# A change to a kernel

A Trainium2 kernel in raw Bass. Each change is traced through the code before it is run; then its result is given, and at the end why.

## The inputs

From the reference program:

~~~python
D_MODEL = 1024
BATCH = 1
SEQ = 1024
DEPTH = 1
D_MIX = 2 * D_MODEL
GLA_HEADS = 4
GLA_DV = D_MIX // 2
GLA_DK = GLA_DV // 2
GLA_HEAD_K = GLA_DK // GLA_HEADS
GLA_HEAD_V = GLA_DV // GLA_HEADS
GLA_GATE_RANK = 16
GLA_GATE_TAU = 16.0
GLA_CHUNK = 64
SSD_DINNER = D_MIX - GLA_DV
SSD_HEADDIM = 64
SSD_HEADS = SSD_DINNER // SSD_HEADDIM
SSD_GROUPS = 2
SSD_HPG = SSD_HEADS // SSD_GROUPS
SSD_STATE = 64
SSD_CONV = 4
SSD_CHUNK = 64
SSD_CONV_DIM = SSD_DINNER + 2 * SSD_GROUPS * SSD_STATE
IN_SIZES = (GLA_DK, GLA_DK, GLA_DV, GLA_DV, GLA_GATE_RANK, SSD_DINNER, SSD_CONV_DIM, SSD_HEADS)
D_IN_PROJ = GLA_DK * 2 + GLA_DV * 2 + GLA_GATE_RANK + SSD_DINNER + SSD_CONV_DIM + SSD_HEADS
MEM_LEN = 256
MEM_HEADS = 4
MEM_HEAD_DIM = D_MODEL // MEM_HEADS
PEER_HEADS = 8
PEER_N_KEYS = 128
PEER_EXPERTS = PEER_N_KEYS * PEER_N_KEYS
PEER_KEY_DIM = 128
PEER_HALF = PEER_KEY_DIM // 2
PEER_TOPK = 16
PEER_BLOCK = 64
DEEPNORM_ALPHA = (2.0 * DEPTH) ** 0.25
LN_EPS = 1e-5
~~~

The reference program's inputs, by name, type and shape:

~~~text
x: float32 [1, 1024, 1024]
mem: float32 [1, 256, 1024]
w_in: float32 [1, 1024, 5408]
gla_wg2: float32 [1, 16, 512]
gla_bg: float32 [1, 512]
gla_norm_g: float32 [1, 256]
ssd_conv_w: float32 [1, 4, 1280]
ssd_conv_b: float32 [1, 1280]
ssd_dt_bias: float32 [1, 16]
ssd_a_log: float32 [1, 16]
ssd_d: float32 [1, 16]
ssd_norm_g: float32 [1, 1024]
w_out: float32 [1, 2048, 1024]
ln1_g: float32 [1, 1024]
ln1_b: float32 [1, 1024]
ca_wq: float32 [1, 1024, 1024]
ca_wk: float32 [1, 1024, 1024]
ca_wv: float32 [1, 1024, 1024]
ca_wo: float32 [1, 1024, 1024]
ln2_g: float32 [1, 1024]
ln2_b: float32 [1, 1024]
peer_wq: float32 [1, 1024, 1024]
peer_keys: float32 [1, 2, 128, 64]
peer_u: float32 [1, 16384, 1024]
peer_v: float32 [1, 16384, 1024]
ln3_g: float32 [1, 1024]
ln3_b: float32 [1, 1024]
~~~

## The kernel

This version passes the check below. Parts that the changes do not touch are left out, as marked.

~~~python
from contextlib import ExitStack
import math
import concourse.bass as bass
from concourse import mybir
F32 = mybir.dt.float32
F32R = mybir.dt.float32r
U32 = mybir.dt.uint32
BF16 = mybir.dt.bfloat16
ALU = mybir.AluOpType
ACT = mybir.ActivationFunctionType
AX = mybir.AxisListType.X
P = 128
SEQ = 1024
D = 1024
TILES = SEQ // P
# ... lines 16 to 19 left out
PHEADS = 8
NKEYS = 128
TOPK = 16
PICKS = PHEADS * TOPK
LAG = TOPK + 4
U_RING = 5
V_RING = 8
QUAD = 32
# ... lines 28 to 74 left out
def allocators(nc, ctx):
    def sb(name, shape, dt):
        return ctx.enter_context(nc.sbuf_tensor(name, shape, dt))
    def psum(name, shape, dt):
        return ctx.enter_context(nc.psum_tensor(name, shape, dt))
# ... lines 80 to 84 left out
def rounded(nc, name, shape):
    with nc.sbuf_tensor(name, shape, F32R) as twin:
# ... lines 87 to 96 left out
def memory_views(shared):
    arena, arena2 = shared["arena"], shared["arena2"]
    split = "p (k n) -> p k n"
    return dict(mem_sb=arena[:, 0:KC * MEM].rearrange(split, k=KC),
# ... lines 101 to 103 left out
                h1=arena[:, 9 * D:10 * D])
def project_inputs(nc, a, scanT_dram, nat_dram, scalars, shared):
    with ExitStack() as ctx:
# ... lines 107 to 163 left out
        with nc.Block() as block:
# ... lines 165 to 220 left out
            def _(pool):
                def split_tr(i, j):
# ... lines 223 to 230 left out
                    pool.tensor_tensor(w_tr_l[j][:, :, :], w_tr[j][:, :, :], w_tr_h[j][:, :, :].bitcast(F32),
                                       ALU.subtract).then_inc(tr_split, 1)
                def split_nat(kind, half):
# ... lines 234 to 241 left out
                    pool.tensor_tensor(w_nat_l[half][:, :, :], w_nat[:, :, :], w_nat_h[half][:, :, :].bitcast(F32),
                                       ALU.subtract).then_inc(nat_split, 1)
# ... lines 244 to 247 left out
                pool.tensor_tensor(w_low_l, w_low[:, :, :], w_low_h.bitcast(F32), ALU.subtract).then_inc(w_low_split, 1)
# ... lines 249 to 253 left out
                for b in range(NTR - 4, NTR):
# ... lines 255 to 258 left out
                    else:
                        last = pool.tensor_tensor(w_nat_l[0][:, ks, :], w_nat[:, ks, :],
                                                  w_nat_h[0][:, ks, :].bitcast(F32), ALU.subtract)
# ... lines 262 to 270 left out
            def _(pe):
                def product(to, stationary, moving, early=False):
                    terms = ((0, 0), (0, 1), (1, 0))
                    for k in range(KC):
                        if early:
                            pe.wait_ge(x_split, 2 * (k + 1))
                        for n, (p, q) in enumerate(terms):
# ... lines 278 to 418 left out
            def _(dve):
# ... lines 420 to 422 left out
                for k in range(KC):
# ... lines 424 to 426 left out
                    dve.tensor_tensor(x_l[:, k, :], x_raw[k], x_h[:, k, :].bitcast(F32),
                                      ALU.subtract).then_inc(x_split, 1)
# ... lines 429 to 432 left out
                def per_head(row):
                    return row.unsqueeze(1).to_broadcast([P, TILES, HEADS_SSD])
                dve.tensor_tensor(dt_tmp[:, 0, :].rearrange(z3, h=HEADS_SSD),
                                  dt_ps[:, 0:TILES * HEADS_SSD].rearrange(z3, h=HEADS_SSD),
                                  per_head(small_rows[:, 0, :]), ALU.add).then_inc(dt_biased, 1)
# ... lines 438 to 443 left out
                dve.scalar_tensor_tensor(dt_tmp[:, 2, :], dt_tmp[:, 0, :], 0.0, dt_tmp[:, 1, :], ALU.max,
                                         ALU.add).then_inc(dve_step, 1)
# ... lines 446 to 449 left out
                dve.scalar_tensor_tensor(a_all[:, :].rearrange(z3, h=HEADS_SSD), dt3, -1.0,
                                         per_head(a_neg[:, :]), ALU.mult, ALU.mult).then_inc(a_ready, 1)
                dve.wait_ge(a_ready, 1)
                dve.tensor_copy(scalars[:, :, 0, :], a_all[:, :].rearrange(z3, h=HEADS_SSD))
                def gate(g):
# ... lines 455 to 458 left out
                    dve.tensor_scalar(t, low_ps[:, :], small_cols[:, g:g + 1], 0.0, ALU.add, ALU.min).then_inc(gate_min, 1)
                    dve.wait_ge(gate_min, g + 1)
                    dve.wait_ge(gate_log, g + 1)
                    dve.tensor_tensor(t, t, conv[g % 2][:, :], ALU.subtract).then_inc(gate_read, 1)
                    dve.wait_ge(gate_read, g + 1)
                    dve.tensor_tensor_scan(t, carry, t, 0.0, ALU.mult, ALU.add).then_inc(gate_sum, 1)
# ... lines 465 to 468 left out
                dve.tensor_scalar(scalars[:, :, 2, :], cs, -1.0, None, ALU.mult)
# ... lines 470 to 472 left out
                dve.tensor_tensor(scalars[:, :, 4, :], scalars[:, :, 5, :], cs, ALU.subtract).then_inc(cs_exp_in, 1)
# ... lines 474 to 476 left out
                dve.tensor_tensor(scalars[:, :, 4, :], scalars[:, :, 4, :], scalars[:, :, 1, :],
                                  ALU.mult)
                dve.wait_ge(staged, NG + NQK)
                for b in range(XBC_BLOCKS):
# ... lines 481 to 484 left out
                    dve.tensor_scalar(conv[j][:, :], padded[j][:, 0:SEQ], taps[:, CONV * b:CONV * b + 1],
                                      small_cols[:, GLA_BLOCKS + CONV * XBC_BLOCKS + b:GLA_BLOCKS + CONV * XBC_BLOCKS + b + 1],
                                      ALU.mult, ALU.add).then_inc(dve_step, 1)
                    for tap in range(1, CONV):
                        dve.wait_ge(dve_step, 3 + 3 * b + tap)
                        last = dve.scalar_tensor_tensor(conv[j][:, :], padded[j][:, tap:tap + SEQ],
                                                        taps[:, CONV * b + tap:CONV * b + tap + 1],
                                                        conv[j][:, :], ALU.mult, ALU.add)
# ... lines 493 to 501 left out
def mix_tokens(nc, a, scanT_dram, nat_dram, scalars, h1_dram, shared):
    with ExitStack() as ctx:
# ... lines 504 to 581 left out
        with nc.Block() as block:
            @block.sync
            def _(sp):
                def load_qkb(t):
                    for w, b0 in enumerate((0, GLA_BLOCKS, 2 * GLA_BLOCKS + XBC_BLOCKS)):
# ... lines 587 to 644 left out
                sp.dma_start(views["h1"], h1_dram[0]).then_inc(shared["h1_loaded"], 16)
# ... lines 646 to 657 left out
            def _(pe):
# ... lines 659 to 678 left out
                def decays(t, s, g):
                    part = f"CS{g}"
                    for c in range(2):
                        pe.matmul(place[part][:, c * 512:(c + 1) * 512], ident16[:, :],
                                  future16[:, :].unsqueeze(1).to_broadcast([P, 4, P]),
                                  start=True, stop=False, skip_group_check=True)
                        for q in range(4):
                            h = 8 * g + 4 * c + q
                            last = pe.matmul(place[part][:, c * 512 + q * P:c * 512 + (q + 1) * P],
                                             scal[:, s, 0, h:h + 1].to_broadcast([P, P]), tri[:, :],
# ... lines 689 to 900 left out
            def _(dve):
# ... lines 902 to 908 left out
                def exponents(t):
                    dve.wait_ge(qkb_loaded, 48 * (t + 1))
                    for lv in range(LEVELS):
                        b, e = pairs(qkb[:, 2, :], lv), pairs(expo[:, lv, :], lv)
                        m = 1 << lv
                        ref = b[:, :, 0, m - 1:m].to_broadcast([P, GLA_BLOCKS * P // (2 * m), m])
                        dve.tensor_tensor(e[:, :, 0, :], ref, b[:, :, 0, :], ALU.subtract)
                        dve.tensor_tensor(e[:, :, 1, :], b[:, :, 1, :], ref, ALU.subtract)
                    b = qkb[:, 2, :].rearrange("p (h u) -> p h u", u=P)
                    dve.tensor_tensor(exp_end[:, :].rearrange("p (h u) -> p h u", u=P),
                                      b[:, :, P - 1:P].to_broadcast([P, GLA_BLOCKS, P]), b,
                                      ALU.subtract).then_inc(expo_in, 1)
                def level_operands(t):
# ... lines 922 to 924 left out
                    for lv in range(LEVELS):
                        e = pairs(expo[:, lv, :], lv)
                        dve.tensor_tensor(pairs(q_lv[:, lv, :], lv)[:, :, 1, :], pairs(qkb[:, 0, :], lv)[:, :, 1, :],
                                          e[:, :, 1, :], ALU.mult)
                        dve.tensor_tensor(pairs(k_lv[:, lv, :], lv)[:, :, 0, :], pairs(qkb[:, 1, :], lv)[:, :, 0, :],
                                          e[:, :, 0, :], ALU.mult)
                    dve.tensor_tensor(q_in[:, :], qkb[:, 0, :], exp_b[:, :], ALU.mult)
                    dve.tensor_tensor(k_end[:, :], qkb[:, 1, :], exp_end[:, :], ALU.mult).then_inc(levels_ready, 1)
                def norm_first(t):
                    dve.wait_ge(made["OUT"], t)
                    dve.wait_ge(x_loaded, 16 * t)
                    dve.scalar_tensor_tensor(x_in[:, :], x_in[:, :], ALPHA, place["OUT"][:, :], ALU.mult,
                                             ALU.add).then_inc(read["OUT"], 1)
# ... lines 938 to 944 left out
                def norm_second(t):
# ... lines 946 to 949 left out
                    dve.tensor_scalar(x_in[:, :], x_in[:, :], moments[:, 0:1], lstd[:, 1:2], ALU.subtract,
                                      ALU.mult).then_inc(norm_step, 1)
                    dve.wait_ge(norm_step, at + 2)
                    dve.tensor_tensor(x_in[:, :], x_in[:, :], ln[:, 0, :], ALU.mult).then_inc(norm_step, 1)
                    dve.wait_ge(norm_step, at + 3)
                    dve.tensor_tensor(x_in[:, :], x_in[:, :], ln[:, 1, :], ALU.add).then_inc(h1_ready, 1)
                def body(t, s):
                    done = [0]
                    def link(ins):
                        done[0] += 1
                        ins.then_inc(dve_step, 1)
                        dve.wait_ge(dve_step, MIX_STEPS * t + done[0])
                    def heads(x, w):
                        return x.rearrange("p (h w) -> p h w", w=w)
                    def each(kind, width, rows=slice(0, P), hs=slice(0, HEADS_SSD)):
                        n = rows.stop - rows.start
                        return scal[rows, s, kind, hs].unsqueeze(2).to_broadcast([n, hs.stop - hs.start, width])
# ... lines 967 to 972 left out
                    dve.tensor_tensor(heads(xdt[:, :], 64), heads(xs[:, :], 64), each(1, 64), ALU.mult)
                    dve.tensor_tensor(heads(xend[:, :], 64), heads(xs[:, :], 64), each(4, 64), ALU.mult)
                    for h in range(GLA_BLOCKS):
                        dve.wait_ge(made[f"L{h}"], t + 1)
                        dve.tensor_tensor(masked[:, :], place[f"L{h}"][:, :],
                                          level_mask[:, :, :].rearrange("p l u -> p (l u)"),
                                          ALU.mult).then_inc(read[f"L{h}"], 1)
                        dve.wait_ge(read[f"L{h}"], t + 1)
                        dve.tensor_reduce(att[:, h, :], masked[:, :].rearrange("p (l u) -> p u l", u=P),
                                          AX, ALU.add).then_inc(att_ready, 1)
                        dve.wait_ge(att_ready, GLA_BLOCKS * t + h + 1)
                    dve.tensor_tensor(heads(skip[:, :], 64), heads(xs[:, :], 64),
                                      d_row[:, :].unsqueeze(2).to_broadcast([P, HEADS_SSD, 64]),
                                      ALU.mult).then_inc(skip_ready, 1)
                    if not final(t):
                        exponents(t + 1)
                    for g in (1, 0):
                        dve.wait_ge(read[f"CS{g}"], t + 1)
                        part = decay[:, 8 * g:8 * g + 8, :]
                        last = dve.tensor_tensor(part, part, place["CB"][:, g * 512:g * 512 + P].unsqueeze(1)
                                                 .to_broadcast([P, 8, P]), ALU.mult)
                    last.then_inc(decay_ready, 1)
                    dve.wait_ge(o_root, t + 1)
                    link(dve.reciprocal(ms[:, 2, 0:4], ms[:, 1, 0:4]))
                    dve.wait_ge(gate_loaded, 32 * (t + 1))
                    for h in range(GLA_BLOCKS):
                        e = slice(h * 256, (h + 1) * 256)
                        last = dve.scalar_tensor_tensor(o_sb[:, e], place["O"][:, e], ms[:, 2, h:h + 1],
                                                        gate_in[:, 0, e], ALU.mult, ALU.mult)
# ... lines 1002 to 1005 left out
                    for h in range(GLA_BLOCKS):
                        e = slice(h * 256, (h + 1) * 256)
                        last = dve.scalar_tensor_tensor(state[:, e], state[:, e], b_last[:, s, h:h + 1],
                                                        place["SN"][:, e], ALU.mult, ALU.add)
# ... lines 1010 to 1015 left out
                    dve.tensor_tensor(heads(y_sb[:, :], 64), heads(place["YO"][:, :], 64), each(3, 64),
                                      ALU.mult).then_inc(read["YO"], 1)
                    dve.wait_ge(read["YO"], t + 1)
                    dve.tensor_tensor(y_sb[:, :], y_sb[:, :], place["YD"][:, :], ALU.add).then_inc(read["YD"], 1)
                    dve.wait_ge(read["YD"], t + 1)
                    dve.tensor_tensor(y_sb[:, :], y_sb[:, :], gate_in[:, 1, :], ALU.mult).then_inc(y_gated, 1)
# ... lines 1022 to 1025 left out
                    for g, rows in enumerate(sides):
                        last = dve.tensor_tensor(heads(hstate[rows, :], 64), heads(hstate[rows, :], 64),
                                                 each(5, 64, rows, slice(8 * g, 8 * g + 8)), ALU.mult)
                    link(last)
                    for g, rows in enumerate(sides):
                        last = dve.tensor_tensor(hstate[rows, :], hstate[rows, :],
                                                 place["HN"][rows, g * 512:(g + 1) * 512], ALU.add)
# ... lines 1033 to 1036 left out
                    link(dve.reciprocal(ms[:, 2, 4:6], ms[:, 1, 4:6]))
                    for g in range(2):
                        e = slice(g * 512, (g + 1) * 512)
                        last = dve.tensor_scalar(y_sb[:, e], y_sb[:, e], ms[:, 2, 4 + g:5 + g], None, ALU.mult)
# ... lines 1041 to 1051 left out
def retrieval_constants(nc, sb, sem):
    return dict(pwq_r=rounded(nc, "pwq_rounded", [P, KC * D]), pwq=sb("pwq", [P, KC, D], F32), keys=sb("keys", [P, NKEYS], F32),
                iota=sb("iota3", [P, NKEYS + TOPK], F32), ln2_r=rounded(nc, "ln2_rounded", [P, 2, D]),
                ln=sb("ln_rows3", [P, 4, D], F32), consts_loaded=sem("consts3_loaded"), pwq_loaded=sem("pwq_loaded"))
def attend_and_retrieve(nc, a, h1_dram, h2_dram, out, shared, kept):
    with ExitStack() as ctx:
# ... lines 1058 to 1064 left out
        u_ring, work, h1, spread_w, vals = carved(shared["arena"], (U_RING * D, 4 * D, D, V_RING * QUAD, 2 * PHEADS * TOPK))
        u_ring = u_ring.rearrange("p (s n) -> p s n", s=U_RING)
        spread_w = spread_w.rearrange("p (s n) -> p s n", s=V_RING)
        vals = vals.rearrange("p (h k) -> p h k", k=TOPK)
        work_r = carved(shared["arena_r"], (U_RING * D, 4 * D))[1]
        v_ring, best = carved(shared["arena2"], (V_RING * D, PHEADS * TOPK))
        v_ring = v_ring.rearrange("p (s n) -> p s n", s=V_RING)
        best = best.rearrange("p (h k) -> p h k", k=TOPK)
        mem_scores_w, mem_values_w = tables[:, 0], tables[:, 1]
        iota16 = iota[:, 0:TOPK]
        row_first = iota[:, NKEYS:NKEYS + TOPK]
# ... lines 1076 to 1082 left out
        pre2 = h1[:, :]
# ... lines 1084 to 1087 left out
        act_u = sb("act_u", [P, 2, TOPK], F32)
        gelu_v = sb("gelu_v", [P, 2, TOPK], F32)
        w_v = sb("w_v", [P, 2, TOPK], F32)
        vidx = sb("vidx", [P, 2 * PHEADS, TOPK], U32)
        bidx = sb("bidx", [P, PHEADS, TOPK], U32)
        vidx_f = vidx[:, :, :].bitcast(F32)
        place_half = (vals[:, PHEADS:2 * PHEADS, :].rearrange("p h k -> p (h k)"), best[:, :, :].rearrange("p h k -> p (h k)"))
        gexp = bidx[:, :, :].bitcast(F32)
        gsum = sb("gsum", [P, PHEADS], F32)
        ginv = sb("ginv", [P, PHEADS], F32)
# ... lines 1098 to 1123 left out
        picksT = h1[:, 0:3 * DT].rearrange("p (w t) -> p w t", w=3)
# ... lines 1125 to 1163 left out
        gate_logits, gate_exp = sem("gate_logits"), sem("gate_exp")
# ... lines 1165 to 1167 left out
        front_step, pick_step = sem("front_step"), sem("pick_step")
# ... lines 1169 to 1205 left out
        with nc.Block() as block:
            @block.sync
            def _(sp):
                def next_h1(f):
# ... lines 1210 to 1213 left out
                    sp.dma_start(h1[:, :], h1_dram[f]).then_inc(h1_loaded, 16)
# ... lines 1215 to 1282 left out
            def _(pool):
                def gather_u(t, s, n):
                    g = PICKS * t + n
                    if t == 0 and n in (0, FIRST_HEADS * TOPK):
# ... lines 1287 to 1294 left out
                def gather_v(t, s, n):
                    g = PICKS * t + n
                    if t == 0 and n in (0, FIRST_HEADS * TOPK):
# ... lines 1298 to 1315 left out
            def _(pe):
# ... lines 1317 to 1337 left out
                def front(f, s, n):
                    if n == 0:
# ... lines 1340 to 1342 left out
                        to_T(h1).then_inc(h1T_made, 1)
# ... lines 1344 to 1384 left out
                    if 53 <= n < 55:
# ... lines 1386 to 1390 left out
                        for r in range(8 * q, 8 * q + 8):
                            half, h = r // PHEADS, r % PHEADS
# ... lines 1393 to 1397 left out
                def turn_dense():
                    pe.wait_ge(dense_loaded, 16)
                    pe.wait_ge(keyscores_ready, TILES)
                    for e, to in enumerate((small[:, :], wide[:, 0:D])):
# ... lines 1402 to 1406 left out
                    for w, kind in enumerate((idx_v, gates_v, idx)):
# ... lines 1408 to 1437 left out
                def dense_v(i):
# ... lines 1439 to 1442 left out
                    for e in range(DENSE):
                        mine = slice(e * P, (e + 1) * P)
                        w_h, w_l = wT_h[:, i % WEIGHED, mine], wT_l[:, i % HALF_KEYS, mine]
                        for n, (w, v) in enumerate(((w_h, vb_h[:, i % 2, :]), (w_h, vb_l[:, i % STREAM, :]),
# ... lines 1447 to 1514 left out
            def _(act):
                def gelus(t, h):
                    act.wait_ge(dot_done, PICKS * t + TOPK * (h + 1))
                    if PHEADS * t + h >= 2:
                        act.wait_ge(w_ready, PHEADS * t + h - 1)
# ... lines 1520 to 1526 left out
                def spread(t, s, n):
                    h, j = n // TOPK, n % TOPK
                    if j == 0:
                        act.wait_ge(w_ready, PHEADS * t + h + 1)
# ... lines 1531 to 1537 left out
                def front(f, s, n):
# ... lines 1539 to 1570 left out
                    if n == 56:
# ... lines 1572 to 1574 left out
                        for c, half in enumerate((wide[:, 0:D], small[:, :])):
# ... lines 1576 to 1600 left out
                def turned_dense():
                    act.wait_ge(dense_turned, 1)
                    for e, source in enumerate((small[:, :], wide[:, 0:D])):
# ... lines 1604 to 1663 left out
                def body(t, s):
                    for n in range(PICKS):
                        if n % TOPK == 0 and n > 0:
                            gelus(t, n // TOPK - 1)
                        elif n == 0 and t > 0:
                            gelus(t - 1, PHEADS - 1)
# ... lines 1670 to 1675 left out
                        if t == 0 and n == 34:
                            gate_exps(range(FIRST_HEADS, PHEADS), 2)
# ... lines 1678 to 1680 left out
                        for f, c in chunks_at(slot):
                            if c == 33:
                                gate_exps(range(PHEADS), f + 2)
# ... lines 1684 to 1692 left out
                def last(t, s):
                    gelus(t - 1, PHEADS - 1)
# ... lines 1695 to 1699 left out
            def _(dve):
                def dot(t, s, n):
# ... lines 1702 to 1709 left out
                    dve.tensor_tensor_reduce(out=row, in0=row, in1=against, scale=1.0, scalar=0.0,
                                             op0=ALU.mult, op1=ALU.add,
                                             accum_out=act_u[:, (n // TOPK) % 2, n % TOPK:n % TOPK + 1]
                                             ).then_inc(dot_done, 1)
                def weigh(t, s, h):
                    dve.wait_ge(gelu_done, PHEADS * t + h + 1)
                    if h == 0 or (t == 0 and h == FIRST_HEADS):
                        dve.wait_ge(gates_ready, 1 if t + h == 0 else t + 2 if h == 0 else 2)
                    if PHEADS * t + h >= 2:
                        dve.wait_ge(diag_ready, PICKS * t + TOPK * (h - 1))
                    dve.tensor_tensor(w_v[:, h % 2, :], gelu_v[:, h % 2, :], gates_v[:, t % KEPT, h * TOPK:(h + 1) * TOPK],
                                      ALU.mult).then_inc(w_ready, 1)
                def norm_stats(x, which, step, at):
                    for c in range(2):
                        last = dve.bn_stats(stats[:, which, c, :], x[:, c * 512:(c + 1) * 512])
                    last.then_inc(step, 1)
                    dve.wait_ge(step, at)
                    return dve.bn_aggr(moments[:, which, :], stats[:, which, :, :].rearrange("p c s -> p (c s)"))
                def norm_apply(to, x, which, step, at):
                    dve.reciprocal(rstd[:, which:which + 1], std[:, which:which + 1]).then_inc(step, 1)
                    dve.wait_ge(step, at)
                    dve.tensor_scalar(x, x, moments[:, which, 0:1], rstd[:, which:which + 1],
                                      ALU.subtract, ALU.mult).then_inc(step, 1)
                    dve.wait_ge(step, at + 1)
                    dve.tensor_tensor(x, x, ln[:, 2 * which, :], ALU.mult).then_inc(step, 1)
                    dve.wait_ge(step, at + 2)
                    return dve.tensor_tensor(to, x, ln[:, 2 * which + 1, :], ALU.add)
                def norm3_a(turn, y3, total, done, count):
                    at = TAIL_STEPS * (turn - 1)
                    dve.wait_ge(done, count)
                    dve.scalar_tensor_tensor(y3, y3, ALPHA, total, ALU.mult, ALU.add).then_inc(acc_copied, 1)
                    dve.wait_ge(acc_copied, turn)
                    norm_stats(y3, 1, tail_step, at + 1).then_inc(var3_ready, 1)
                def norm3_b(turn, y3):
                    at = TAIL_STEPS * (turn - 1)
                    dve.wait_ge(std3_ready, turn)
                    norm_apply(y3, y3, 1, tail_step, at + 2).then_inc(y3_ready, 1)
                done = {front_step: 0, pick_step: 0}
                def link(ins, step):
                    done[step] += 1
                    ins.then_inc(step, 1)
                    dve.wait_ge(step, done[step])
                def front(f, s, n):
                    if n == 13:
                        dve.wait_ge(att_made, f + 1)
                        link(dve.tensor_reduce(rowmax[:, :], wide[:, 0:D].rearrange("p (h m) -> p h m", m=MEM),
                                               AX, ALU.max), front_step)
                        dve.tensor_scalar(negmax[:, :], rowmax[:, :], -MEM_SCALE, None,
                                          ALU.mult).then_inc(negmax_ready, 1)
                    if n == 16:
                        dve.wait_ge(probs_exp, f + 1)
                        dve.reciprocal(pinv[:, :], psums[:, :]).then_inc(pinv_ready, 1)
                    if n == 31:
                        dve.wait_ge(ca_made, f + 1)
                        link(dve.scalar_tensor_tensor(pre2, h1[:, :], ALPHA, wide[:, 0:D], ALU.mult,
                                                      ALU.add), front_step)
                        norm_stats(pre2, 0, front_step, done[front_step] + 1).then_inc(var2_ready, 1)
                        done[front_step] += 1
                    if n == 34:
                        dve.wait_ge(std2_ready, f + 1)
                        link(dve.reciprocal(rstd[:, 0:1], std[:, 0:1]), front_step)
                        link(dve.tensor_scalar(pre2, pre2, moments[:, 0, 0:1], rstd[:, 0:1], ALU.subtract,
                                               ALU.mult), front_step)
                    if n == 35:
                        link(dve.tensor_tensor(pre2, pre2, ln[:, 0, :], ALU.mult), front_step)
                    if n == 36:
                        dve.tensor_tensor(h2[:, 0, :] if f == 0 else pre2, pre2, ln[:, 1, :],
                                          ALU.add).then_inc(h2_ready, 1)
                def regroup(to, source):
                    for r in range(SIDE):
                        for c in range(SIDE):
                            last = dve.tensor_copy(
                                to[r * QUAD:(r + 1) * QUAD, :].rearrange("p (b c) -> p b c", c=SIDE)[:, :, c],
                                source[c * QUAD:(c + 1) * QUAD, :].rearrange("p (b r) -> p b r", r=SIDE)[:, :, r])
                    return last
                def top_picks(f, c, hs, turn):
                    G, h0, h1 = len(hs), hs[0], hs[-1] + 1
                    picks = slice(h0 * TOPK, h1 * TOPK)
                    where = v_ring[:, V_RING - 1, :] if f == 0 and h0 == 0 else scores
                    size = G * TOPK * TOPK
                    rows = [half * PHEADS + h for half in range(2) for h in hs]
                    quarter = rows[c % 4 * len(rows) // 4:(c % 4 + 1) * len(rows) // 4]
                    side = (c - 21) % 2
# ... lines 1793 to 1798 stand in the diff
                        return where[:, g * CELLS:(g + 1) * CELLS]
                    if 0 <= c < 4:
                        if c == 0:
                            dve.wait_ge(keyscores_ready, f + 1)
                        for q in quarter:
                            last = dve.max(vals[:, q, 0:8], raw(q))
                        if c == 3:
                            link(last, pick_step)
                    if 4 <= c < 8:
                        for q in quarter:
                            last = dve.max_index(vidx[:, q, 0:8], vals[:, q, 0:8], raw(q))
                        if c == 7:
                            link(last, pick_step)
                    if 8 <= c < 12:
                        for q in quarter:
                            last = dve.match_replace(raw(q), vals[:, q, 0:8], raw(q), LEAST)
                        if c == 11:
                            link(last, pick_step)
                    if 12 <= c < 16:
                        for q in quarter:
                            last = dve.max(vals[:, q, 8:16], raw(q))
                        if c == 15:
                            link(last, pick_step)
                    if 16 <= c < 20:
                        for q in quarter:
                            last = dve.max_index(vidx[:, q, 8:16], vals[:, q, 8:16], raw(q))
                        if c == 19:
                            link(last, pick_step)
                    if c == 20:
                        v4 = vals[:, :, :].rearrange("p (c h) k -> p c h k", c=2)
                        cells = where[:, 0:G * CELLS].rearrange("p (h m) -> p h m", m=CELLS)
                        made = 0
                        for first, count, width in BANDS:
                            band = cells[:, :, made:made + count * width].rearrange("p h (i j) -> p h i j", j=width)
                            last = dve.tensor_tensor(
                                band, v4[:, 0, h0:h1, first:first + count].unsqueeze(3).to_broadcast([P, G, count, width]),
                                v4[:, 1, h0:h1, 0:width].unsqueeze(2).to_broadcast([P, G, count, width]), ALU.add)
                            made += count * width
                        link(last, pick_step)
                    if 21 <= c < 23:
                        for g, h in some:
                            last = dve.max(best[:, h, 0:8], cell(g))
                        if c == 22:
                            link(last, pick_step)
                    if 23 <= c < 25:
                        if c == 23 and f > 1:
                            dve.wait_ge(gates_ready, min(f, GATHERED - 1) + 2 - (f < GATHERED))
                        for g, h in some:
                            last = dve.max_index(bidx[:, h, 0:8], best[:, h, 0:8], cell(g))
                        if c == 24:
                            link(last, pick_step)
                    if 25 <= c < 27:
                        for g, h in some:
                            last = dve.match_replace(cell(g), best[:, h, 0:8], cell(g), LEAST)
                        if c == 26:
                            link(last, pick_step)
                    if 27 <= c < 29:
                        for g, h in some:
                            last = dve.max(best[:, h, 8:16], cell(g))
                        if c == 28:
                            link(last, pick_step)
                    if 29 <= c < 31:
                        for g, h in some:
                            last = dve.max_index(bidx[:, h, 8:16], best[:, h, 8:16], cell(g))
                        if c == 30:
                            link(last, pick_step)
                    if c == 31:
                        flat = bidx[:, h0:h1, :].rearrange("p h k -> p (h k)")
                        bits = where[:, 0:4 * G * TOPK].rearrange("p (w n) -> p w n", w=4)
                        bits_u = where[:, 0:4 * G * TOPK].bitcast(U32).rearrange("p (w n) -> p w n", w=4)
                        for w, mask in enumerate((8, 4, 2, 1)):
                            dve.tensor_scalar(bits_u[:, w, :], flat, mask, None, ALU.bitwise_and)
                        dve.tensor_copy(vidx_f.rearrange("p (c h) k -> p c h k", c=2)[:, :, h0:h1, :],
                                        vidx[:, :, :].rearrange("p (c h) k -> p c h k", c=2)[:, :, h0:h1, :])
                        link(dve.tensor_copy(place_half[0][:, picks], flat), pick_step)
# ... lines 1874 to 1882 stand in the diff
                            last = dve.scalar_tensor_tensor(bits[:, w, :], place_half[0][:, picks], bound, bits[:, w, :],
                                                            ALU.is_lt, ALU.mult)
# ... lines 1885 to 1906 stand in the diff
                        if f == 0:
                            dve.wait_ge(idx_ready, turn)
                            regroup(idx_v[:, kept_at, picks], idx[:, kept_at, picks]).then_inc(idx_v_ready, 1)
                    if c == 38 and f >= GATHERED:
                        dve.sem_inc(idx_ready, 1)
                    if c == GATES_CHUNK:
                        dve.wait_ge(gate_exp, turn)
                        link(dve.tensor_reduce(gsum[:, h0:h1], gexp[:, h0:h1, :], AX, ALU.add), pick_step)
                        link(dve.reciprocal(ginv[:, h0:h1], gsum[:, h0:h1]), pick_step)
                        gates = gexp if f < GATHERED else (
                            idx[:, kept_at, :].bitcast(F32).rearrange("p (h k) -> p h k", k=TOPK))
                        last = dve.tensor_tensor(gates[:, h0:h1, :], gexp[:, h0:h1, :],
                                                 ginv[:, h0:h1].unsqueeze(2).to_broadcast([P, G, TOPK]), ALU.mult)
                        if f == 0:
                            link(last, pick_step)
                            regroup(gates_v[:, kept_at, picks], gexp.rearrange("p h k -> p (h k)")[:, picks]
                                    ).then_inc(gates_ready, 1)
                        else:
                            last.then_inc(gates_made if f < GATHERED else picks_ready, 1)
                def hots(b, q):
                    turn = b * GROUPS + q
                    if turn == 0:
                        dve.wait_ge(picksT_ready, 1)
                    if turn >= 2:
                        dve.wait_ge(chosen_made, turn - 1)
                    def per_token(w, n):
                        return picksT[:, w, q * TOKENS:(q + 1) * TOKENS].unsqueeze(2).to_broadcast([P, TOKENS, n])
                    def names(first, n):
                        return iota[:, first:first + n].unsqueeze(1).to_broadcast([P, TOKENS, n])
                    dve.tensor_tensor(hot1[:, q % 2, :, :], names(b * HALF_KEYS, HALF_KEYS), per_token(0, HALF_KEYS),
                                      ALU.is_equal).then_inc(hot_step, 1)
                    dve.tensor_tensor(hot2[:, q % 2, :, :], names(0, NKEYS), per_token(1, NKEYS), ALU.is_equal)
                    dve.wait_ge(hot_step, turn + 1)
                    dve.tensor_tensor(hot1[:, q % 2, :, :], hot1[:, q % 2, :, :], per_token(2, HALF_KEYS),
                                      ALU.mult).then_inc(hot_ready, 1)
                def dense_weigh(i):
                    dve.wait_ge(gelu_d_done, i + 1)
                    dve.wait_ge(chosen_ready, GROUPS * (i // HALF_KEYS + 1))
                    at = chosen[:, i % HALF_KEYS, :]
                    dve.tensor_tensor(at, at, gelu_d[:, i % WEIGHED, :], ALU.mult).then_inc(wT_ready, 1)
                    dve.wait_ge(wT_ready, WT_STEPS * i + 1)
                    dve.tensor_copy(wT_h[:, i % WEIGHED, :], at).then_inc(wT_ready, 1)
                    dve.wait_ge(wT_ready, WT_STEPS * i + 2)
                    dve.tensor_tensor(wT_l[:, i % HALF_KEYS, :], at, wT_h[:, i % WEIGHED, :].bitcast(F32),
                                      ALU.subtract).then_inc(wT_ready, 1)
                def dense_low(i):
                    dve.wait_ge(vb_h_ready, i + 1)
                    dve.tensor_tensor(vb_l[:, i % STREAM, :], vb_ring[:, i % STREAM, :], vb_h[:, i % 2, :].bitcast(F32),
                                      ALU.subtract).then_inc(vb_l_ready, 1)
                def dense(tick):
                    b, r = tick // HALF_TICKS, tick % HALF_TICKS
                    if r < GROUP_TICKS:
                        for q in (2 * r, 2 * r + 1):
                            hots(b, q)
                    at, base = r - GROUP_TICKS, b * HALF_KEYS
                    if at in (2, 3):
                        dense_weigh(base + at - 2)
                    elif at >= 4 and at % 2 == 0 and at <= 2 * HALF_KEYS - 2:
                        dense_weigh(base + at // 2)
                    for i in split_at(tick - 1):
                        dense_low(i)
                dve.memset(eps[:, :], LN_EPS).then_inc(consts_loaded, 1)
                for c in range(SIDE):
                    rows = slice(c * QUAD, (c + 1) * QUAD)
                    dve.tensor_copy(comb[rows, :], ident[rows, rows]).then_inc(comb_ready, 1)
                for n in range(FRONT_STAGES):
                    if n == 34:
                        dve.wait_ge(consts_loaded, 49)
                    front(0, 0, n)
                for c in range(CHUNKS):
                    top_picks(0, c, range(FIRST_HEADS), 1)
                def body(t, s):
                    for n in range(PICKS):
                        dot(t, s, n)
                        if t == 0 and 1 <= n <= CHUNKS:
                            top_picks(0, n - 1, range(FIRST_HEADS, PHEADS), 2)
                        if n % TOPK == 2 and n > TOPK:
                            weigh(t, s, n // TOPK - 1)
                        elif n == 2 and t > 0:
                            weigh(t - 1, 1 - s, PHEADS - 1)
# ... lines 1987 to 1993 left out
                        for f, c in chunks_at(slot):
                            top_picks(f, c, range(PHEADS), f + 2)
# ... lines 1996 to 2004 left out
                def last(t, s):
                    weigh(t - 1, 1 - s, PHEADS - 1)
# ... lines 2007 to 2009 left out
def program(nc, a, out):
    scanT = nc.dram_tensor("scanT_dram", (2 * GLA_BLOCKS + XBC_BLOCKS + GLA_BLOCKS, P, SEQ), F32).ap()
    nat = nc.dram_tensor("nat_dram", (3, TILES, P, D), F32).ap()
    h1 = nc.dram_tensor("h1_dram", (TILES, P, D), F32).ap()
    h2 = nc.dram_tensor("h2_dram", (TILES, P, D), F32).ap()
    with ExitStack() as ctx:
        sb, psum, sem = allocators(nc, ctx)
        shared = shared_memory(nc, sb, sem)
        with ExitStack() as inner:
            scalars = inner.enter_context(nc.sbuf_tensor("scalars", [P, TILES, KINDS, HEADS_SSD], F32))
            project_inputs(nc, a, scanT, nat, scalars, shared)
            mix_tokens(nc, a, scanT, nat, scalars, h1, shared)
        attend_and_retrieve(nc, a, h1, h2, out, shared, retrieval_constants(nc, sb, sem))
def kernel(**inputs):
# ... lines 2024 to 2028 left out
    def chunks(w):
        return w.reshape(-1, P, w.shape[-1]).transpose(1, 0, 2)
    def rows(*v):
        return np.broadcast_to(np.stack(v)[None], (P, len(v), v[0].shape[-1]))
# ... lines 2033 to 2049 left out
    given = {
# ... lines 2051 to 2053 left out
        "w_tr": np.stack([chunks(w_tr[:, i:i + P]) for i in range(0, w_tr.shape[1], P)]),
        "w_nat": np.stack([chunks(w_nat[:, i:i + 512]) for i in range(0, w_nat.shape[1], 512)]),
# ... lines 2056 to 2062 left out
        "future16": np.where(u[:, None] > u[None], -1e30, 0.0).astype(ml_dtypes.bfloat16),
# ... lines 2064 to 2076 left out
        "iota": np.broadcast_to(np.concatenate([np.arange(NKEYS), firsts]).astype(np.float32), (P, NKEYS + TOPK)),
# ... lines 2078 to 2080 left out
    for name, v in given.items():
        v = np.ascontiguousarray(v)
        arrays[f"in_{name}_dram"] = v
        args[name] = nc.dram_tensor(f"in_{name}_dram", v.shape, _mybir.dt.from_np(v.dtype), kind="ExternalInput").ap()
# ... lines 2085 to 2088 left out
~~~

## The check

Each version is built for the chip and then run in the instruction-level simulator with its race detector on. The run must end, and the outputs must be finite and agree with the reference within bounds. A version can fail by a data race, a semaphore race, a deadlock, NaN or inf, wrong values, a read of memory that it has not written, or a refusal by the build. The simulator fills memory that was never written with NaN and refuses most reads of bytes that still belong to an earlier tile. The race detector takes semaphore waits and drains, with what follows from them, as order. Queue order serves between TensorE's matmuls and transposes, except in the row-tile case below; on another engine it does not order a compute instruction's write after an earlier compute instruction's read, whatever the distance. It also counts as data races, when nothing orders them, two engines on one PSUM bank and 32-partition quadrant, reads included; two matmuls from different row tiles of one tiling mode into one bank and quadrant; and two Pool instructions in which different Q7 cores both read or both write the same 16 partitions, the cores being counted from each operand's start partition. A wait on an engine's compute instruction covers its earlier compute instructions. Most reads of SBUF or PSUM bytes last written under another tensor's name are refused, padding included.

## Change 1, to the kernel above

~~~diff
--- before.py
+++ after.py
@@ -1793,6 +1793,10 @@
                     kept_at = f % KEPT
                     ihalf = (idx_v[:, kept_at, :].bitcast(F32), gates_v[:, kept_at, :])
                     some = list(enumerate(hs))[side * G // 2:(side + 1) * G // 2]
+                    where16 = where.bitcast(BF16)
+                    GT = G * TOPK
+                    place16, names16, marks16 = ([where16[:, size + (2 * i + half) * GT:size + (2 * i + half + 1) * GT].rearrange(
+                        "p (k h) -> p k h", h=G) for half in range(2)] for i in range(3))
                     def raw(q):
                         return scores[:, q * NKEYS:(q + 1) * NKEYS]
                     def cell(g):
@@ -1874,9 +1878,14 @@
                         dve.tensor_tensor(gexp[:, h0:h1, :], best[:, h0:h1, :],
                                           best[:, h0:h1, 0:1].to_broadcast([P, G, TOPK]),
                                           ALU.subtract).then_inc(gate_logits, 1)
-                        dve.tensor_copy(vals[:, h0:h1, 0:1], vidx_f[:, h0:h1, 0:1])
-                        dve.tensor_tensor(vals[:, h0:h1, 1:TOPK], vidx_f[:, h0:h1, 1:TOPK],
-                                          vidx_f[:, h0:h1, 0:TOPK - 1], ALU.subtract)
+                        dve.tensor_copy(place16[0], bidx[:, h0:h1, :].rearrange("p h k -> p k h"))
+                        first_names = vidx_f[:, h0:h1, :].rearrange("p h k -> p k h")
+                        dve.tensor_copy(names16[0][:, 0:1, :], first_names[:, 0:1, :])
+                        dve.tensor_tensor(names16[0][:, 1:TOPK, :], first_names[:, 1:TOPK, :],
+                                          first_names[:, 0:TOPK - 1, :], ALU.subtract)
+                        dve.tensor_copy(names16[1], vidx_f[:, PHEADS + h0:PHEADS + h1, :].rearrange("p h k -> p k h"))
+                        for half, marks in enumerate((row_first, iota16)):
+                            dve.tensor_copy(marks16[half], marks.unsqueeze(2).to_broadcast([P, TOPK, G]))
                         link(dve.tensor_copy(bits, bits_u), pick_step)
                         for w, (first, _, _) in enumerate(BANDS[1:]):
                             bound = float(sum(rows * width for at, rows, width in BANDS if at < first))
@@ -1885,22 +1894,20 @@
                         link(last, pick_step)
                         link(dve.tensor_reduce(place_half[1][:, picks], bits.rearrange("p w n -> p n w"), AX, ALU.add),
                              pick_step)
+                        link(dve.tensor_copy(place16[1], place_half[1][:, picks].rearrange("p (h k) -> p k h", h=G)), pick_step)
                     if 32 <= c < 38:
                         half = (c - 32) // 3
-                        w4 = where[:, 0:size].rearrange("p (h k j) -> p h k j", k=TOPK, j=TOPK)
-                        w3 = where[:, 0:size].rearrange("p (a j) -> p a j", j=TOPK)
-                        wide_shape = [P, G * TOPK, TOPK]
+                        w4 = where16[:, 0:size].rearrange("p (j k h) -> p j k h", j=TOPK, k=TOPK)
+                        shape = [P, TOPK, TOPK, G]
                         if c in (32, 35):
-                            marks = (row_first, iota16)[half]
-                            link(dve.tensor_tensor(w3, place_half[half][:, picks].unsqueeze(2).to_broadcast(wide_shape),
-                                                   marks.unsqueeze(1).to_broadcast(wide_shape),
+                            link(dve.tensor_tensor(w4, place16[half].unsqueeze(1).to_broadcast(shape),
+                                                   marks16[half].unsqueeze(2).to_broadcast(shape),
                                                    (ALU.is_ge, ALU.is_equal)[half]), pick_step)
                         if c in (33, 36):
-                            names = (vals, vidx_f)[half][:, half * PHEADS + h0:half * PHEADS + h1, :]
-                            link(dve.tensor_tensor(w4, w4, names.unsqueeze(2).to_broadcast([P, G, TOPK, TOPK]),
-                                                   ALU.mult), pick_step)
+                            link(dve.tensor_tensor(w4, w4, names16[half].unsqueeze(2).to_broadcast(shape), ALU.mult), pick_step)
                         if c in (34, 37):
-                            link(dve.tensor_reduce(ihalf[half][:, picks], w3, AX, ALU.add), pick_step)
+                            link(dve.tensor_reduce(ihalf[half][:, picks].rearrange("p (h k) -> p k h", h=G),
+                                                   w4.rearrange("p j k h -> p k h j"), AX, ALU.add), pick_step)
                     if c == 38 and f < GATHERED:
                         dve.scalar_tensor_tensor(idx[:, kept_at, picks], ihalf[0][:, picks], float(NKEYS),
                                                  ihalf[1][:, picks], ALU.mult, ALU.add).then_inc(idx_ready, 1)
~~~

### Trace

1. The diff, in order.
 - Hunk 1 adds `where16 = where.bitcast(BF16)` and six bf16 views, two each of `place16`, `names16`, `marks16`, at bf16 element `size + (2*i+half)*GT` of `where`.
 - Hunk 2, at c == 31, removes two writes to `vals`. It adds a copy of `bidx` to `place16[0]`, name differences to `names16[0]`, names to `names16[1]`, and marks from `row_first` and `iota16`.
 - Hunk 3 adds a linked copy of `place_half[1]` to `place16[1]`. For c = 32..37 it turns the selection table into bf16, laid out (j, k, h), and reduces it over j into `ihalf`.
 - No semaphore is added. `pick_step` gets one more increment per call of c == 31, through `link`.

2. Space in `where`. With `size = 256*G` and `GT = 16*G`, the views span bf16 elements 256G to 352G, which are floats 128G to 176G. For G = PHEADS = 8 that ends at float 1408; `raw` names 16 rows of 128, so `scores` holds 2048. For the first group `where` is one slot of `v_ring`, 1024 floats. The removed `w4` needed 256G floats there, so G is at most 4 and the new end is at most 704. It fits.

3. Do the views overlap `bits`? `bits` is `where[:, 0:4*G*TOPK]`, floats 0 to 64G. The new table is bf16 0 to 256G, floats 0 to 128G. The views start at float 128G, past both. The table overlays `bits` at c == 32, but the reduce that reads `bits` is linked and so is the copy after it. At c == 31 the cells were last read at c = 29 and 30, and c == 30 ends in `link(last, pick_step)`. This closes. The value of `CELLS` is not printed, but those reads are complete whichever floats they cover.

4. Sources of `names16`. `vidx_f` is converted by the `dve.tensor_copy(vidx_f...)` that stands before `link(dve.tensor_copy(place_half[0][:, picks], flat), pick_step)`. The wait inside `link` is on a later Vector instruction and covers the earlier copy. Both name copies and the subtraction come after it, so their input is complete. `row_first` and `iota16` are constants. The removed differences in `vals` had one printed user, the removed `names` line. This closes.

5. Source of `place16[0]`. The new line is
 `dve.tensor_copy(place16[0], bidx[:, h0:h1, :].rearrange("p h k -> p k h"))`.
 What is in `bidx` then? The setup says `gexp = bidx[:, :, :].bitcast(F32)`, so `gexp` and `bidx` are the same bytes. Directly ahead of the new line stands
 `dve.tensor_tensor(gexp[:, h0:h1, :], best..., ALU.subtract).then_inc(gate_logits, 1)`.
 It overwrites precisely `bidx[:, h0:h1, :]` with fp32 logits. The place numbers survive only in `place_half[0]`, copied and linked one instruction earlier; the new line does not read that copy.

6. Is there an order between these two? Taking the first call, f = 0, h0 = 0, G = FIRST_HEADS, c = 31: the linked copy makes `pick_step` reach `done`, and the Vector queue waits for that. Next comes the subtraction, which increments `gate_logits` only. No Vector wait on `gate_logits` stands between it and the copy; the next instruction is the copy of the same bytes. The Trainium skill's Vector engine page says that the drain after each Vector instruction does not make a same-engine read after write safe, and that a semaphore wait removes the stale read. So a write and a following read of `bidx` overlap with nothing ordering them.

7. A second party on the bytes. `gate_logits` is the signal for the exponentials: later `dve.wait_ge(gate_exp, turn)` precedes a reduction of `gexp`, and the Scalar engine has `gate_exps(range(FIRST_HEADS, PHEADS), 2)`. The body of `gate_exps` is left out, so its exact output is not relied on. If it writes `gexp` in place, as the names suggest, that write is also unordered with the new read, because the increment is posted before the read is issued. Step 6 stands without it.

8. Values, if a schedule completed the subtraction first. A logit is 0 or negative; a negative fp32 read as U32 is above 2^31. In `place16[0]` it becomes about 3e9 in bf16. At c == 32 `is_ge` against `row_first` would then be true for all j, so every difference is summed and each such pick gets the last first-half name. The index would be wrong. That is a finite fault behind the race.

9. Repeats: the second call for f = 0 with h0 = FIRST_HEADS and every f from 1 on with G = 8 execute the same pair with the same absence of a wait. No `if` skips it.

10. The remaining operands. Names lie in 0..127, differences within ±127, places below 256 and marks are small integers, so bf16 holds them exactly. `place16[1]` is written after the linked reduce and is itself linked. `marks16`, `names16` and `place16[0]` are followed by `link(dve.tensor_copy(bits, bits_u), pick_step)`, which covers them before c == 32. Operand shapes `[P, TOPK, TOPK, G]` agree, and the broadcast dims are j for `place16`/`names16` and k for `marks16`: [j, k, h] on each side. The reduction view "p k h j" sums j, and its fp32 output is written in (k, h) order over `(h k)` memory, which matches. The products wait for the mask through `link`. Nothing further fails here.

11. Weighing. The layout, the space and the bf16 exactness hold. The fault met first is the read of `bidx` straight after its alias `gexp` is written, at c == 31 of the first `top_picks` call. It is on every schedule, since no wait lies between the two instructions. Wrong indices come behind it, since the values read are logits in place of positions. The forecast is a data race.

Verdict before the run: it fails with a data race (chance of passing: 3 in 100).

### Result

The version failed with a data race.

~~~text
RaceCondition: Single-core race (core 0)
READ(bidx) without proper synchronization with prior op WRITE(bidx) which is DVE instruction #735, but this READ is only synchronized with DVE instructions through #734.
Prior Instruction I-22527 : DVE TensorTensor wait:S[pick_step]>=12 out=[dt.float32@bidx_set:[[128, 128], [1, 48]]] in=[dt.float32@arena2_set+8192:[[8320, 128], [1, 48]], dt.float32@arena2_set+8192:[[8320, 128], [16, 3], [0, 16]]] op=AluOpType.subtract  update:S[gate_logits]++1
Current Instruction I-22528 : DVE TensorCopy out=[dt.bfloat16@arena2_set+15104:[[16640, 128], [1, 48]]] in=[dt.uint32@bidx_set:[[128, 128], [1, 16], [16, 3]]] 
~~~

## Trying a fix

Step 5 found it: I-22527, Vector #735, writes `bidx` as `gexp`; I-22528 reads `bidx` as uint32, synchronized only through #734. A wait would deliver logits (step 8), so the copy must read the linked fp32 places in `place_half[0]`.

~~~diff
--- before.py
+++ after.py
@@ -1879,5 +1879,5 @@
                                           best[:, h0:h1, 0:1].to_broadcast([P, G, TOPK]),
                                           ALU.subtract).then_inc(gate_logits, 1)
-                        dve.tensor_copy(place16[0], bidx[:, h0:h1, :].rearrange("p h k -> p k h"))
+                        dve.tensor_copy(place16[0], place_half[0][:, picks].rearrange("p (h k) -> p k h", h=G))
                         first_names = vidx_f[:, h0:h1, :].rearrange("p h k -> p k h")
                         dve.tensor_copy(names16[0][:, 0:1, :], first_names[:, 0:1, :])
~~~

`place_half[0]` was filled from `flat` and linked before the subtraction, so the copy reads finished positions and touches `bidx` no more. The place copy adds no semaphore step and no space, and its shape is [P, TOPK, G] on both sides. What remains is what the race hid: bf16 exactness of `row_first`, whose values are left out, and any left-out wait that counts `pick_step`. Both look unlikely to fail. Chance of passing: 89 in 100.

The patched version passed the check.

The run confirms that this reported race is gone and that the outputs agree within the check's bounds; the patched version was not run on a chip. The patch cures the fault and gives up no part of the change or overlap. "must read" is too strong: moving the `gexp` subtraction to directly below `link(dve.tensor_copy(bits, bits_u), pick_step)` would also put it after the read, with a wait between.

## Why change 1 failed

Two names for the same bytes are one buffer to the message's rule: a read needs a wait or a drain that covers the last write under either name. Before the change, the last integer read of `bidx` at c == 31 filled `place_half[0]` and was linked ahead of the logits; the printed reads of `gexp` come after `gate_exp`.

A chip would be exposed too: by the code, a read that follows the write sees fp32 logit bits taken as U32, giving wrong first-half names, and the skill page adds that some elements could be stale. Not run on a chip.

The trace in hindsight. The forecast was right, and by the true cause. Steps 5 and 6 decided it, and they hold. Step 10 misnames a broadcast: `names16[half].unsqueeze(2)` is broadcast over k, not j; the layout is still right. The space recount of step 2 holds: for the printed G = 3 the views run from float 384 to 528, and `arena2_set+15104` is 14336 + 768 in bf16 elements. Step 7 rests in part on the left-out body of `gate_exps` and says so. Its "posted before the read is issued" is not assured: the increment fires when the subtraction completes, and the read may be issued before that or after it. An in-place write by the Scalar engine would be unordered because the increment does not wait for the read; the message names only the Vector pair. Step 8's wrong values were not run. The patched version has neither fault, since its copy reads `place_half[0]`. Its pass settles the doubts about bf16 exactness and about left-out waits on `pick_step` for this check.

To carry over. When a change adds a read of a buffer that has a bitcast alias, find the last write under either name before that read. If the read wants the data of that write, a wait or a drain between the two that covers the write is enough, provided that no later write of the same bytes, such as another engine's in place, is unordered with the read. If it wants the data from before that write, it must stand before the alias is overwritten, with a wait or a drain between the two, or take a copy saved before then, because a wait after the overwrite orders the access but leaves the wrong data.
